# A change to a kernel

A Trainium2 kernel in Tile. Each change is traced through the code before it is run; then its result is given, and at the end why.

## The inputs

From the reference program:

~~~python
D_MODEL = 1024
BATCH = 1
SEQ = 256
DEPTH = 1
CHUNK = 64
Q_BLOCK = 128
SB_HEADS = 8
SB_HEAD_DIM = 64
SB_WIDTH = SB_HEADS * SB_HEAD_DIM
RW_HEADS = 8
RW_HEAD_DIM = 64
RW_WIDTH = RW_HEADS * RW_HEAD_DIM
W_LORA = 64
A_LORA = 64
G_LORA = 128
GN_EPS = RW_HEAD_DIM * 1e-5
N_BRANCH = 2
SB_COLS = 3 * SB_WIDTH
RW_COLS = 3 * RW_WIDTH + W_LORA + A_LORA + G_LORA
GATE_COLS = N_BRANCH * D_MODEL
IN_COLS = SB_COLS + RW_COLS + GATE_COLS
D_FF = ((8 * D_MODEL + 3 * 256 - 1) // (3 * 256)) * 256
RMS_EPS = 1e-6
MEM_LEN = 256
ATT_WIDTH = D_MODEL // 2
HEAD_DIM = 64
N_ATT_HEADS = ATT_WIDTH // HEAD_DIM
CONV_WIDTH = D_MODEL - ATT_WIDTH
CONV_K = 3
DILATED_PATTERNS = ((128, 1), (512, 4), (2048, 16))
N_MEM_HEADS = 4
MEM_HEAD_DIM = D_MODEL // N_MEM_HEADS
D_FF_2 = 4 * D_MODEL
NORM_EPS = 1e-6
NEG_INF = -1e30
IN_COLS_2 = 3 * ATT_WIDTH + 3 * CONV_WIDTH
_drawn_inputs = setup_inputs
def setup_inputs(seed=0):
    out = dict(first_inputs(seed))
    for name, value in second_inputs(seed + 1).items():
        if name != "x":
            out[name + "_2"] = value
    return out
def setup_inputs(seed=0):
    import zlib
    import numpy as np
    out = dict(_drawn_inputs(seed))
    spreads = {}
    factors = {'lnx_b': 4.558,
     'g_mix_2': 6.088,
     'g_attn_out_2': 8.0,
     'g_conv_out_2': 8.0,
     'g_xattn_2': 8.0,
     'g_mem_2': 8.0,
     'g_mlp_2': 7.439,
     'g_final_2': 2.725}
    for name, (base, spread) in spreads.items():
        noise = np.random.default_rng([zlib.crc32(name.encode()), seed]).standard_normal(out[name].shape)
        drawn = base * np.exp(spread * noise) if base else spread * noise
        out[name] = __import__('jax').numpy.asarray(drawn.astype(out[name].dtype))
    for name, factor in factors.items():
        out[name] = (out[name] * factor).astype(out[name].dtype)
    return out
~~~

## The kernel

This version passes the check below. Parts that the changes do not touch are left out, as marked.

~~~python
import math
from contextlib import ExitStack
import concourse.bass as bass
import concourse.tile as tile
from concourse import mybir
from concourse._compat import with_exitstack
F32 = mybir.dt.float32
F32R = mybir.dt.float32r
BF16 = mybir.dt.bfloat16
AF = mybir.ActivationFunctionType
ALU = mybir.AluOpType
AX = mybir.AxisListType
PSUM = bass.MemoryType.PSUM
DRAM = bass.MemoryType.DRAM
P = 128
T = 256
D = 1024
KC = D // P
# ... lines 19 to 24 stand in the diff
CH = 64
FF = 2816
NEG = -1e30
EPS = 1e-6
GN_EPS = HD * 1e-5
VECS = [
    ("norm_mix_pre", 8), ("b_gate", 16), ("mu_rw", 14), ("a0", 4), ("k_k", 4), ("k_a", 4),
    ("r_k", 4), ("lnx_w", 4), ("lnx_b", 4), ("norm_mix_post", 8), ("norm_ffn_pre", 8),
    ("norm_ffn_post", 8), ("g_mix_2", 8), ("conv_w_2", 12), ("g_attn_out_2", 4),
    ("g_conv_out_2", 4), ("g_xattn_2", 8), ("g_mem_2", 8), ("g_mlp_2", 8), ("g_final_2", 8),
]
VOFF = {}
_o = 0
for _n, _c in VECS:
    VOFF[_n] = _o
# ... lines 40 to 46 stand in the diff
COFF = {}
_o = 0
for _n, _c in CONSTS:
    COFF[_n] = (_o, _c)
    _o += _c
NCST = _o
NRES = COFF["eyeT"][0]
# ... lines 54 to 68 left out
class Net:
    def __init__(self, ctx, tc, io, dbg=None):
        self.tc, self.nc, self.io = tc, tc.nc, io
        self.dbg = dbg
        self.last_table = None
        self.queue, self.ready = [], []
        nc = self.nc
        pool = lambda name, bufs=1, **k: ctx.enter_context(tc.tile_pool(name=name, bufs=bufs, **k))
        self.keep = pool("keep")
# ... lines 78 to 89 stand in the diff
    def load_c(self, pool, name):
        o, w = COFF[name]
        t = pool.tile([P, w], F32, name=name)
        self.nc.scalar.dma_start(t, self.io["cst"][:, o:o + w])
        return t
    def v(self, name, i):
        o = VOFF[name] + i
        return self.vec[:, o:o + 1]
# ... lines 98 to 111 left out
    def plan(self, *items):
        for name, groups in items:
            per = -(-(WEIGHTS[name][0] // P) // KS)
            self.queue += [(name, g * per + b) for g in groups for b in range(per)]
    def fetch(self, ahead):
        while self.queue and len(self.ready) < ahead:
            name, i = self.queue.pop(0)
            self.ready.append((name, i, self.slab(name, i)))
    def slab(self, name, i):
# ... lines 121 to 123 left out
        raw = self.pr.tile([P, SW], F32, tag="wraw", name="wraw")
        hi = self.ph.tile([P, SW], F32R, tag="whi", name="whi")
        lo = self.pl.tile([P, SW], F32R, tag="wlo", name="wlo")
        nc.sync.dma_start(raw[:, :w], self.io[name][off:off + P * w].rearrange("(p n) -> p n", p=P))
# ... lines 128 to 132 left out
    def group(self, name, g, xh, xl, tok=False):
        per = -(-(WEIGHTS[name][0] // P) // KS)
        ps = self.pmm.tile([P, 2, T], F32, tag="mm", name="mm")
        for b in range(per):
            self.fetch(AHEAD)
            which, i, (hi, lo, k0, m) = self.ready.pop(0)
            assert (which, i) == (name, g * per + b), (which, i, name, g, b)
            for c in range(2):
                cc = slice(c * P, (c + 1) * P)
                for k in range(m):
                    for t, (w, a) in enumerate(((hi, xh), (hi, xl), (lo, xh))):
                        first = b == 0 and c == 0 and k == 0 and t == 0
                        last = b == per - 1 and c == 1 and k == m - 1 and t == 2
                        if tok:
                            lhsT, rhs = a[:, k0 + k, cc], w[:, k, :]
                        else:
                            lhsT, rhs = w[:, k, cc], a[:, k0 + k, :]
# ... lines 150 to 157 stand in the diff
        self.nc.scalar.copy(hi, src)
        self.nc.vector.tensor_sub(lo, src, hi.bitcast(F32))
    def rstd(self, pool, src, width, tag):
        acc = None
        for s in src:
# ... lines 163 to 180 stand in the diff
        return r
# ... lines 182 to 188 stand in the diff
        for s in src:
            acc = self.sumsq(pool, s, acc)
        self.nc.vector.tensor_add(acc[:, 0, :], acc[:, 0, :], acc[:, 1, :])
# ... lines 192 to 198 stand in the diff
            self.split(h, hi[:, 2 * i:2 * i + 2, :], lo[:, 2 * i:2 * i + 2, :])
def pairs(t):
    return [t[:, i:i + 2, :] for i in range(0, t.shape[1], 2)]
@with_exitstack
def network(ctx, tc, io, out, dbg=None):
# ... lines 204 to 211 stand in the diff
    nc.vector.memset(eps[:, 2:3], GN_EPS)
    nc.vector.memset(eps[:, 3:4], 10.0 * math.log(2.0))
# ... lines 214 to 220 stand in the diff
    for g in range(FF // 256):
        n.plan(("w_ffn_gate", [g]), ("w_ffn_up", [g]))
# ... lines 223 to 229 stand in the diff
    with ExitStack() as mid:
        mem = mid.enter_context(tc.tile_pool(name="mem", bufs=1, reuse_waits="tile"))
        kT = mem.tile([P, KC, T], F32, name="kT")
        vm = mem.tile([P, 2, D], F32, name="vm")
        kv = memory(n, mem, tmp, kT, vm)
        branch_add(n, tmp, mem, "w_o", n.xh, n.xl, "norm_mix_post")
        n.dump("x1", n.x.rearrange("p j c -> p (j c)"))
        kv(0, 1, 2)
        ffn(n, tmp)
        kv(3, 4, 5)
        hybrid(n, tmp)
# ... lines 241 to 251 stand in the diff
            return s4.tile([P, *(shape or (NP, T))], F32, tag="s4", name=name)
        def B(name, *shape):
            return b4.tile([P, *(shape or (NP, T))], F32, tag="b4", name=name)
        xin = [S("x0"), S("x1")]
# ... lines 256 to 270 stand in the diff
        r = n.rstd(tmp, xp, D, "rs")
        n.normed(tmp, xp, r, "norm_mix_pre", n.xh, n.xl)
        omu = one.tile([P, 14], F32, name="omu")
        o = VOFF["mu_rw"]
        nc.vector.tensor_scalar(omu, n.vec[:, o:o + 14], -1.0, 1.0, op0=ALU.mult, op1=ALU.add)
        pad = [one.tile([P, 2, T + 1], F32, name=f"pad{i}") for i in range(2)]
        for t in pad:
# ... lines 278 to 286 left out
        shifted(0, xs, 0)
        kf = S("k")
        shifted(1, kf, 0)
        shifted(2, kf, 2)
        n.table("sigmoid_and_others")
        n.act(xs[0:64, 0, :], xs[0:64, 0, :], AF.Tanh)
        sg = S("sg", 2, 512)
# ... lines 294 to 300 stand in the diff
        for i in range(2):
            ps = n.ax("apre")
            for c in range(2):
                j = 2 * i + c
                n.mm(ps[:, c * T:(c + 1) * T], lora[64:128, j * P:(j + 1) * P], xs[64:128, 0, :],
                     start=c == 0)
                n.act(aT[:, j, :], ps[:, c * T:(c + 1) * T], AF.Sigmoid, bias=n.v("a0", j))
        n.act(xs[:, 1, :], xs[:, 1, :], AF.Sigmoid)
        gT = S("g")
        for i in range(2):
            ps = n.ax("gpre")
            for c in range(2):
                j = 2 * i + c
                n.mm(ps[:, c * T:(c + 1) * T], gup[:, j * P:(j + 1) * P], xs[:, 1, :], start=c == 0)
# ... lines 315 to 321 stand in the diff
            ps = n.ax("cum")
            for c in range(2):
# ... lines 324 to 330 stand in the diff
                  scale=-lam)
        c16 = lambda t: t.rearrange("p j (c s) -> p (j c) s", s=CH)
        e5 = lambda e, h: e.rearrange("p (j h c) s -> p j h c s", h=2, c=2)[:, :, h]
        f5 = lambda t, h: t.rearrange("p j (h c s) -> p j h c s", h=2, s=CH)[:, :, h]
        Pex, Pin, Pend = EP[:, :, 0:CH], EP[:, :, 1:CH + 1], EP[:, :, CH:CH + 1]
        DP = one.tile([P, 2, NP, CH], F32, name="DP")
        for c in range(2):
            pe = EP.rearrange("p (j c) s -> p j c s", c=4)[:, :, 1 + c, CH:CH + 1]
            e64 = n.c("eye64").rearrange("p (o s) -> p o s", o=1).to_broadcast([P, NP, CH])
            nc.vector.tensor_mul(DP[:, c, :, :], e64, pe.to_broadcast([P, NP, CH]))
        kk = S("kk")
        for j in range(NP):
# ... lines 343 to 352 stand in the diff
            nc.vector.tensor_mul(kk[:, 2 * i:2 * i + 2, :], kk[:, 2 * i:2 * i + 2, :], cl)
        AR = [S(f"AR{h}", NP, 2, P) for h in range(2)]
        for h in range(2):
            nc.vector.tensor_mul(AR[h][:, :, 0, :].rearrange("p j (c s) -> p j c s", c=2),
                                 f5(kk, h), e5(Pex, h))
        nc.vector.tensor_mul(kk, kk, aT)
        nc.vector.tensor_mul(kk, kk, EN)
# ... lines 360 to 367 left out
        be, ke = S("be"), S("ke")
        pend = Pend.to_broadcast([P, 4 * NP, CH])
        nc.vector.tensor_mul(c16(be), c16(bt), pend)
        nc.vector.tensor_mul(c16(ke), c16(kap), pend)
        RX = [S(f"R{h}", NP, 2, P) for h in range(2)]
        BK = [S(f"BK{h}", NP, 2, P) for h in range(2)]
        for h in range(2):
            for q in range(2):
                ps = n.ax("tr")
                for i in range(2):
                    for k, src in enumerate((be, ke)):
                        nc.tensor.transpose(ps[:, (2 * i + k) * P:(2 * i + k + 1) * P],
                                            src[:, 2 * q + i, h * P:(h + 1) * P], n.c("ident"))
                nc.scalar.copy(BK[h][:, 2 * q:2 * q + 2, :, :],
                               ps.rearrange("p (i k s) -> p i k s", i=2, k=2))
            ps = n.ax("tr")
# ... lines 384 to 390 stand in the diff
            nc.vector.tensor_mul(AR[h][:, :, 1, :].rearrange("p j (c s) -> p j c s", c=2),
                                 f5(rT, h), e5(Pin, h))
        shifted(5, vT, 0)
        shifted(6, vT, 2)
        Vt = S("Vt", 2, NP, P)
        for h in range(2):
            ps = n.ax("tr")
            for j in range(NP):
                nc.tensor.transpose(ps[:, j * P:(j + 1) * P], vT[:, j, h * P:(h + 1) * P],
                                    n.c("ident"))
            nc.scalar.copy(Vt[:, h, :, :], ps.rearrange("p (j s) -> p j s", j=NP))
        bon = S("bon")
        for j in range(NP):
            nc.vector.scalar_tensor_tensor(bon[:, j, :], rT[:, j, :], n.v("r_k", j), k2[:, j, :],
                                           op0=ALU.mult, op1=ALU.mult)
        gb = S("gb")
        for i in range(2):
            ps = n.ax("bonus")
            n.mm(ps, n.c("blk"), bon[:, 2 * i:2 * i + 2, :])
            nc.vector.tensor_mul(gb[:, 2 * i:2 * i + 2, :], ps.rearrange("p (c t) -> p c t", c=2),
                                 vT[:, 2 * i:2 * i + 2, :])
        for j in range(NP):
# ... lines 413 to 419 stand in the diff
        scrM = dr.tile([2, NH, 4, 32, 32], F32, name="scrM")
        for h in range(2):
            for j in range(NP):
                psn = n.ax("nv")
                for r_ in range(2):
                    rr = slice(64 * r_, 64 * r_ + 64)
                    ar = AR[h][rr, j, :, :].rearrange("p a s -> p (a s)")
                    ps = n.ax("mgnh")
                    n.mm(ps[:, :T], bt[rr, j, h * P:(h + 1) * P], ar)
# ... lines 429 to 435 stand in the diff
                    n.mm(psn[rr, P:2 * P], vs, nh[:, 1, :], start=False)
                nc.scalar.copy(RX[h][:, j, 1, :], psn[:, 0:P])
                nc.scalar.copy(Y0[:, j, h * P:(h + 1) * P], psn[:, P:2 * P])
        qs, ks, vs_ = B("qs"), B("ks"), B("vs", 2, 512)
        for g in range(2):
            ps = n.group("w_sb", g, n.xh, n.xl)
            nc.scalar.activation(qs[:, 2 * g:2 * g + 2, :], ps, AF.Copy, scale=HD ** -0.5)
# ... lines 443 to 451 left out
                nc.sync.dma_start(scrM[h, :, b, :, :].rearrange("u i t -> i u t"), M[h][bb, :, bb])
        Q = S("Q", 32, 32)
        qf = Q.rearrange("p i t -> p (i t)")
        for e in range(2):
            nc.sync.dma_start(qf[64 * e:64 * e + 64], scrM.rearrange("h u b i t -> (h u b) (i t)"))
        nc.vector.memset(qf[:, 0:1024:33], 1.0)
        Ti = one.tile([P, 16, 32], F32, name="Ti")
# ... lines 459 to 465 stand in the diff
        scrT = dr.tile([2, NH, 4, 32, 32], F32, name="scrT")
        sT = scrT.rearrange("h u b (e i) t -> e (h u b) (i t)", e=2)
        for e in range(2):
            nc.sync.dma_start(sT[e], Ti[64 * e:64 * e + 64].rearrange("p c t -> p (c t)"))
        TT = [S(f"TT{h}", NH, P) for h in range(2)]
        low = n.c("low32").rearrange("p (o c) -> p o c", o=1).to_broadcast([P, NH, P])
        for h in range(2):
            nc.gpsimd.memset(TT[h], 0.0)
            for b in range(4):
# ... lines 475 to 481 stand in the diff
        nc.scalar.copy(sbm, sbf)
        idb = one.tile([P, P], BF16, name="idb")
        nc.scalar.copy(idb, n.c("ident"))
# ... lines 485 to 511 stand in the diff
        Sd = [one.tile([P, NP, P], F32, name=f"Sd{c}") for c in range(3)]
# ... lines 513 to 521 stand in the diff
                    u = 4 * q + i
# ... lines 523 to 534 stand in the diff
                src = px.rearrange("p (j r a s) -> p j r a s", j=2, r=2, a=2)
                for i in range(2):
                    for r_ in range(2):
                        (nc.scalar.copy if r_ else nc.vector.tensor_copy)(
                            X[:, 2 * q + i, :, 64 * r_:64 * r_ + 64], src[:, i, r_])
            pg = n.ax("pg")
            py = n.ax("pgu")
            for j in range(NP):
                for r_ in range(2):
                    rr = slice(64 * r_, 64 * r_ + 64)
                    g = G[h][:, 2 * j + r_, :]
# ... lines 546 to 552 stand in the diff
        def state(c, X, prev):
            h, cc = c // 2, slice(CH * (c % 2), CH * (c % 2) + CH)
            if prev is not None:
                pa = n.ax("pa")
                for j in range(NP):
                    n.mm(pa[:, j * P:(j + 1) * P], X[cc, j, 0, :], BK[h][cc, j, 0, :], start=j == 0)
                for r_ in range(2):
# ... lines 560 to 563 left out
            pb = n.ax("pb")
            for j in range(NP):
                o = pb[:, j * P:(j + 1) * P]
                n.mm(o, BK[h][cc, j, 1, :], Vt[cc, h, j, :], start=j == 0)
                n.mm(o, BK[h][cc, j, 0, :], X[cc, j, 1, :], start=False)
            if prev is not None:
                for j in range(NP):
                    n.mm(pb[:, j * P:(j + 1) * P], Ac[c - 1][:, j, :], prev[:, j, :], start=False)
# ... lines 572 to 574 left out
                    Sd[c][rr, :, rr], pb[rr, :].rearrange("p (j s) -> p j s", j=NP)[:, :, rr])
            return Sd[c]
        def outputs(h):
            cs = [c for c in (2 * h, 2 * h + 1) if c > 0]
            ps = n.ax("ys")
            w = len(cs) * CH
            tt = slice(cs[0] * CH, (h + 1) * P)
# ... lines 582 to 588 stand in the diff
        s1 = state(0, X0, None)
        s2 = state(1, X0, s1)
        outputs(0)
        X1 = solve(1)
        state(2, X1, s2)
        outputs(1)
        n.dump("Y", Y0.rearrange("p j c -> p (j c)"))
# ... lines 596 to 604 left out
        gates(0)
        gates(1)
        n.table("sigmoid_and_others")
        sig(0)
        sig(1)
        for g in range(4):
            ps = n.group("w_sb_out", g, sh, sl)
# ... lines 612 to 620 stand in the diff
            n.mm(ps, n.c("blk"), Y0[:, ii, :])
# ... lines 622 to 632 stand in the diff
            nc.vector.tensor_mul(yi, yi, gw[:, ii, :])
            nc.vector.tensor_add(yi, yi, gb[:, ii, :])
            n.split(yi, oh[:, ii, :], ol[:, ii, :])
        n.dump("o_rw", yc.rearrange("p j c -> p (j c)"))
        gates(2)
        gates(3)
        n.table("sigmoid_and_others")
        sig(2)
        sig(3)
        n.table("natural_log_exp_and_others")
# ... lines 643 to 649 stand in the diff
def branch_add(n, tmp, pool, w, hi, lo, gname):
    nc = n.nc
    f = pool.tile([P, KC, T], F32, tag="f", name="f")
    acc = None
    for g in range(4):
        ps = n.group(w, g, hi, lo)
        acc = n.sumsq(tmp, ps, acc)
        for c in range(2):
            nc.scalar.activation(f[:, 2 * g + c, :], ps[:, c, :], AF.Copy, scale=n.v(gname, 2 * g + c))
    r = n.rstd_of(tmp, acc, D, "rs").rearrange("p (o t) -> p o t", o=1).to_broadcast([P, 2, T])
# ... lines 660 to 666 left out
def ffn(n, tmp):
    nc, tc = n.nc, n.tc
    with tc.tile_pool(name="ffn", bufs=1, reuse_waits="tile") as pool:
        r = n.rstd(tmp, pairs(n.x), D, "rs")
        n.normed(tmp, pairs(n.x), r, "norm_ffn_pre", n.xh, n.xl)
        n.table("silu_and_others")
        fh = pool.tile([P, FF // P, T], F32R, name="fh")
# ... lines 674 to 683 stand in the diff
        branch_add(n, tmp, pool, "w_ffn_down", fh, fl, "norm_ffn_post")
    n.dump("x2", n.x.rearrange("p j c -> p (j c)"))
def memory(n, mem, tmp, kT, vm):
    nc = n.nc
    m = mem.tile([P, KC, T], F32, tag="f", name="mraw")
    nc.scalar.dma_start(m.rearrange("p c t -> p (c t)"), n.io["mem"])
    mh = mem.tile([P, KC, T], F32R, name="memh")
# ... lines 691 to 701 left out
def hybrid(n, tmp):
    nc, tc = n.nc, n.tc
    with ExitStack() as ctx:
        pool = ctx.enter_context(tc.tile_pool(name="hyb", bufs=1, reuse_waits="tile"))
# ... lines 706 to 719 left out
        at = pool.tile([P, NP, T], F32, name="at")
        dil = n.load_c(pool, "dil").rearrange("p (h s) -> p h s", h=2)
        for j in range(NP):
            po = n.ax("po")
            for r_ in range(2):
                rr = slice(64 * r_, 64 * r_ + 64)
                pz = n.ax("pz")
                n.mm(pz[:, 0:P], q[rr, j, 0:P], k[rr, j, 0:P])
                n.mm(pz[:, P:P + T], q[rr, j, P:T], k[rr, j, :], start=False)
                sc = tmp.tile([P, 384], F32, tag="t15", name="sc", bufs=5)
                st = tmp.tile([P, 8], F32, tag="st", name="st", bufs=4)
                w = tmp.tile([P, 384], F32, tag="t15", name="w", bufs=5)
                for h, cols in enumerate((slice(0, P), slice(P, P + T))):
                    nc.vector.tensor_tensor_reduce(
                        sc[:, cols], pz[:, cols], dil[:, h, :P * (h + 1)], 1.0, -NEG,
# ... lines 735 to 741 left out
                pt = n.ax("pt")
                nc.tensor.transpose(pt[:, 0:P], w[:, 0:P], n.c("ident"))
                nc.tensor.transpose(pt[:, P:T], w[:, P:T], n.c("ident"))
                nc.tensor.transpose(pt[:, T:T + P], w[:, T:T + P], n.c("ident"))
                wt = tmp.tile([P, 384], F32, tag="t15", name="wt2", bufs=5)
                nc.scalar.copy(wt, pt[:, :384])
                hc = slice((2 * j + r_) * 64, (2 * j + r_) * 64 + 64)
                n.mm(po[rr, 0:T], v[:, 0, hc], wt[:, 0:T])
                n.mm(po[rr, P:T], v[:, 1, hc], wt[:, T:384], start=False)
            nc.vector.tensor_copy(at[:, j, :], po[:, :T])
# ... lines 752 to 782 left out
def cross(n, tmp, kT, vm):
    nc, tc = n.nc, n.tc
    with ExitStack() as ctx:
        pool = ctx.enter_context(tc.tile_pool(name="xat", bufs=1, reuse_waits="tile"))
        acc = n.scaled(tmp, pairs(n.x), "g_xattn_2", n.xh, n.xl)
        pr = n.ax("rtok")
        for t in range(2):
            n.mm(pr[:, t:t + 1], acc[:, t * P:(t + 1) * P], n.ones[:, 0:1], start=t == 0)
        rt = pool.tile([P, 4], F32, name="rt")
        n.act(rt[:, 0:2], pr[:, 0:2], AF.Ln, bias=n.eps, scale=1.0 / D)
        n.act(rt[:, 0:2], rt[:, 0:2], AF.Exp, scale=-0.5)
        nc.vector.tensor_scalar(rt[:, 2:4], rt[:, 0:2], -1.0, None, op0=ALU.mult)
        oh = pool.tile([P, KC, T], F32R, name="xoh")
        ol = pool.tile([P, KC, T], F32R, name="xol")
        for h in range(4):
            q = pool.tile([P, 2, T], F32, tag="xq", name="xq", bufs=2)
            ps = n.group("w_q_mem_2", h, n.xh, n.xl)
            nc.scalar.activation(q, ps, AF.Copy, scale=-1.0 / 16.0)
            pz = n.ax("pz")
            for t in range(2):
                for c in range(2):
# ... lines 804 to 810 stand in the diff
            for t in range(2):
                n.act(w[:, t, :], pz[:, t * T:(t + 1) * T], AF.Exp, scale=rt[:, 2 + t:3 + t],
                      bias=st[:, t:t + 1],
                      accum_out=st[:, 2 + t:3 + t])
            nc.vector.reciprocal(st[:, 4:6], st[:, 2:4])
            for t in range(2):
                nc.vector.tensor_scalar(w[:, t, :], w[:, t, :], st[:, 4 + t:5 + t], None,
                                        op0=ALU.mult)
            pt = n.ax("pt")
            for s in range(2):
# ... lines 821 to 834 stand in the diff
    n.dump("x4", n.x.rearrange("p j c -> p (j c)"))
def mlp(n, tmp, out):
    nc, tc = n.nc, n.tc
    with ExitStack() as ctx:
        pool = ctx.enter_context(tc.tile_pool(name="mlp", bufs=1, reuse_waits="tile"))
# ... lines 840 to 846 stand in the diff
        ah = pool.tile([P, 32, T], F32R, name="ah")
# ... lines 848 to 856 stand in the diff
        y = pool.tile([P, KC, T], F32, name="y")
        acc = None
# ... lines 859 to 865 stand in the diff
            for c in range(2):
                nc.scalar.activation(y[:, 2 * g + c, :], t[:, c, :], AF.Copy,
                                     scale=n.v("g_final_2", 2 * g + c))
        r = n.rstd_of(tmp, acc, D, "rs").rearrange("p (o t) -> p o t", o=1).to_broadcast([P, 2, T])
        o = out.rearrange("(c p) t -> p c t", p=P)
        for i in range(0, KC, 2):
            nc.vector.tensor_mul(y[:, i:i + 2, :], y[:, i:i + 2, :], r)
            (nc.sync if i % 4 else nc.scalar).dma_start(o[:, i:i + 2, :], y[:, i:i + 2, :])
def constants():
    import numpy as np
    i = np.arange(P)
    f = np.float32
    c = {}
# ... lines 879 to 885 stand in the diff
    c["suffix"] = np.where(i[:, None] >= i[None, :], f(-1), f(0))
    c["negones"] = np.full((P, P), -1, f)
    tri = np.where(i[:, None] < i[None, :], f(0), f(NEG))
    c["sbmask"] = np.concatenate([tri, np.zeros((P, P), f), tri], 1)
    e = np.zeros((2, 16, 32), f)
    for a in range(2):
# ... lines 892 to 894 left out
    c["low32"] = (same & (i[:, None] // 32 != i[None, :] // 32)).astype(f)
# ... lines 896 to 898 left out
    n = ((t - s <= 128).astype(int) + ((t - s) % 4 == 0) + ((t - s) % 16 == 0)) * (s <= t)
    b = np.where(n > 0, -np.log(np.maximum(n, 1)), -NEG).astype(f)
    c["dil"] = b.reshape(2, P, T).transpose(1, 0, 2).reshape(P, 512)
    return np.ascontiguousarray(np.concatenate([c[k].reshape(P, w) for k, w in CONSTS], 1))
def arrays_of(inputs):
    import numpy as np
    g = {k: np.asarray(v) for k, v in inputs.items()}
# ... lines 906 to 914 left out
    a["vec"] = np.ascontiguousarray(np.concatenate([vecs[k].reshape(c, P).T for k, c in VECS], 1))
    a["cst"] = constants()
    a["lora"] = np.ascontiguousarray(np.concatenate([g["w_up"][0], g["a_up"][0]], 0))
    a["g_up"] = np.ascontiguousarray(g["g_up"][0])
    a["w0"] = np.ascontiguousarray(g["w0"][0])
# ... lines 920 to 933 left out
def kernel(**inputs):
# ... lines 935 to 938 left out
    arrays, io = {}, {}
    for name, a in arrays_of(inputs).items():
        arrays[f"in_{name}"] = a
        io[name] = nc.dram_tensor(f"in_{name}", a.shape, mybir.dt.from_np(a.dtype), kind="ExternalInput").ap()
    out = nc.dram_tensor("out_0", (D, T), F32, kind="ExternalOutput").ap()
    with tile.TileContext(nc) as tc:
        network(tc, io, out)
    r = run_bass_kernel_spmd(nc, [arrays], core_ids=[0])
    return np.ascontiguousarray(r.results[0]["out_0"].T).reshape(1, T, D)
~~~

## The check

Each version is built for the chip and then run in the instruction-level simulator with its race detector on. The run must end, and the outputs must be finite and agree with the reference within bounds. A version can fail by a data race, a semaphore race, a deadlock, NaN or inf, wrong values, a read of memory that it has not written, or a refusal by the build. The simulator fills memory that was never written with NaN and refuses most reads of bytes that still belong to an earlier tile. Tile gives a tile its slot at its first write; tiles of one tag take their slots in the order in which the code first writes them, while other ready work may be reordered; a deadlock over slots is found when the kernel is built.

## Change 1, to the kernel above

~~~diff
--- before.py
+++ after.py
@@ -19,6 +19,7 @@
 KS = 4
 SW = KS * 256
 AHEAD = 3
+T2 = 4
 HD = 64
 NH = 8
 NP = NH // 2
@@ -40,7 +41,7 @@
     _o += _c
 NVEC = _o
 CONSTS = [
-    ("ident", 128), ("blk", 128), ("tri", 128), ("wmask", 256),
+    ("ident", 128), ("blk", 128), ("wmask", 256),
     ("suffix", 128), ("negones", 128), ("low32", 128), ("eye64", 64),
     ("eyeT", 512), ("sbmask", 384), ("dil", 512),
 ]
@@ -78,12 +79,14 @@
         self.pr = pool("wraw", 3)
         self.ph = pool("whi", 4)
         self.pl = pool("wlo", 4)
-        self.pmm = pool("pmm", 3, space=PSUM)
-        self.pax = pool("pax", 5, space=PSUM)
         self.cst = self.keep.tile([P, NRES], F32, name="cst")
         self.vec = self.keep.tile([P, NVEC], F32, name="vec")
         self.xh = self.keep.tile([P, KC, T], F32R, name="xh")
         self.xl = self.keep.tile([P, KC, T], F32R, name="xl")
+    def psum(self, ctx, **bufs):
+        for k, b in bufs.items():
+            p = ctx.enter_context(self.tc.tile_pool(name=k, bufs=b, space=PSUM, reuse_waits="tile"))
+            setattr(self, "p" + k, p)
     def c(self, name):
         o, n = COFF[name]
         return self.cst[:, o:o + n]
@@ -150,8 +153,10 @@
                         self.nc.tensor.matmul(ps[:, c, :], lhsT, rhs, start=first, stop=last,
                                               skip_group_check=True)
         return ps
-    def ax(self, name="ax"):
+    def ax(self, name):
         return self.pax.tile([P, 512], F32, tag="ax", name=name)
+    def sx(self, name):
+        return self.psx.tile([P, 512], F32, tag="sx", name=name)
     def mm(self, out, lhsT, rhs, start=True, stop=True):
         self.nc.tensor.matmul(out, lhsT, rhs, start=start, stop=stop, skip_group_check=True)
     def split(self, src, hi, lo):
@@ -163,18 +168,18 @@
             acc = self.sumsq(pool, s, acc)
         return self.rstd_of(pool, acc, width, tag)
     def sumsq(self, pool, s, acc):
-        sq = pool.tile([P, 2, T], F32, tag="t2", name="sq", bufs=7)
+        sq = pool.tile([P, 2, T], F32, tag="t2", name="sq", bufs=T2)
         self.nc.scalar.activation(sq, s, AF.Square)
         if acc is None:
             return sq
-        a2 = pool.tile([P, 2, T], F32, tag="t2", name="sqa", bufs=7)
+        a2 = pool.tile([P, 2, T], F32, tag="t2", name="sqa", bufs=T2)
         self.nc.vector.tensor_add(a2, acc, sq)
         return a2
     def rstd_of(self, pool, acc, width, tag):
         ps = self.ax("ssum")
         self.nc.vector.tensor_add(acc[:, 0, :], acc[:, 0, :], acc[:, 1, :])
         self.mm(ps[:, :T], self.ones, acc[:, 0, :])
-        lg = pool.tile([P, T], F32, tag="t1", name="lg", bufs=6)
+        lg = pool.tile([P, T], F32, tag="t1", name="lg", bufs=1)
         r = pool.tile([P, T], F32, tag=tag, name=tag)
         self.act(lg, ps[:, :T], AF.Ln, bias=self.eps, scale=1.0 / width)
         self.act(r, lg, AF.Exp, scale=-0.5)
@@ -182,7 +187,7 @@
     def scaled(self, pool, src, gname, hi, lo):
         acc = None
         for i, s in enumerate(src):
-            h = pool.tile([P, 2, T], F32, tag="t2", name="nh", bufs=7)
+            h = pool.tile([P, 2, T], F32, tag="t2", name="nh", bufs=T2)
             for j in range(2):
                 self.nc.scalar.activation(h[:, j, :], s[:, j, :], AF.Copy, scale=self.v(gname, 2 * i + j))
             self.split(h, hi[:, 2 * i:2 * i + 2, :], lo[:, 2 * i:2 * i + 2, :])
@@ -192,7 +197,7 @@
         return acc[:, 0, :]
     def normed(self, pool, src, r, gname, hi, lo):
         for i, s in enumerate(src):
-            h = pool.tile([P, 2, T], F32, tag="t2", name="nh", bufs=7)
+            h = pool.tile([P, 2, T], F32, tag="t2", name="nh", bufs=T2)
             for j in range(2):
                 self.nc.vector.scalar_tensor_tensor(
                     h[:, j, :], s[:, j, :], self.v(gname, 2 * i + j), r, op0=ALU.mult, op1=ALU.mult)
@@ -204,8 +209,6 @@
     nc = tc.nc
     n = Net(ctx, tc, io, dbg)
     keep = n.keep
-    nc.scalar.dma_start(n.vec, io["vec"])
-    nc.scalar.dma_start(n.cst, io["cst"][:, :NRES])
     eps = keep.tile([P, 4], F32, name="eps")
     nc.vector.memset(eps[:, 0:1], EPS)
     nc.vector.memset(eps[:, 1:2], 1.0)
@@ -214,7 +217,6 @@
     n.ones = keep.tile([P, P], F32, name="ones")
     nc.vector.memset(n.ones, 1.0)
     n.eps, n.one, n.gneps, n.kkb = (eps[:, i:i + 1] for i in range(4))
-    tmp = ctx.enter_context(tc.tile_pool(name="tmp", bufs=1))
     n.plan(("w_rw", range(7)), ("w_sb", range(6)), ("w_gate", range(4)), ("w_sb_out", range(4)),
            ("w_gate", range(4, 8)), ("w_rw_out", range(4)), ("w_o", range(4)),
            ("w_kv_mem_2", range(3)))
@@ -223,7 +225,9 @@
     n.plan(("w_ffn_down", range(4)), ("w_kv_mem_2", range(3, 6)), ("w_in_2", range(12)),
            ("w_out_2", range(4)), ("w_kv_mem_2", range(6, 8)), ("w_q_mem_2", range(4)),
            ("w_o_mem_2", range(4)), ("w_up_2", range(16)), ("w_down_2", range(4)))
-    first(n, tmp)
+    first(n)
+    tmp = ctx.enter_context(tc.tile_pool(name="tmp", bufs=1, reuse_waits="tile"))
+    n.psum(ctx, mm=4, ax=4)
     res = ctx.enter_context(tc.tile_pool(name="res", bufs=1, reuse_waits="tile"))
     n.x = res.tile([P, KC, T], F32, name="x")
     nc.scalar.dma_start(n.x.rearrange("p c t -> p (c t)"), io["x"])
@@ -241,11 +245,13 @@
         kv(6, 7)
         cross(n, tmp, kT, vm)
     mlp(n, tmp, out)
-def first(n, tmp):
+def first(n):
     nc, tc = n.nc, n.tc
     with ExitStack() as ctx:
+        tmp = ctx.enter_context(tc.tile_pool(name="tmp1", bufs=1))
+        n.psum(ctx, mm=2, ax=3, sx=3)
         one = ctx.enter_context(tc.tile_pool(name="one", bufs=1))
-        s4 = ctx.enter_context(tc.tile_pool(name="s4", bufs=16))
+        s4 = ctx.enter_context(tc.tile_pool(name="s4", bufs=14))
         b4 = ctx.enter_context(tc.tile_pool(name="b4", bufs=7))
         dr = ctx.enter_context(tc.tile_pool(name="dr", bufs=1, space=DRAM))
         def S(name, *shape):
@@ -256,15 +262,16 @@
         for i in range(4):
             nc.sync.dma_start(xin[i // 2][:, 2 * (i % 2):2 * (i % 2) + 2, :].rearrange("p c t -> p (c t)"),
                               n.io["x"][:, i * 512:(i + 1) * 512])
-        nc.scalar.dma_start(n.vec, n.io["vec"])
-        nc.scalar.dma_start(n.cst, n.io["cst"][:, :NRES])
+        nc.sync.dma_start(n.vec, n.io["vec"])
+        n.fetch(AHEAD)
+        nc.sync.dma_start(n.cst, n.io["cst"][:, :NRES])
         lg = S("lg", 2, 512)
         lora, gup = lg[:, 0, :], lg[:, 1, :]
-        nc.scalar.dma_start(lora, n.io["lora"])
-        nc.scalar.dma_start(gup, n.io["g_up"])
+        nc.sync.dma_start(lora, n.io["lora"])
+        nc.sync.dma_start(gup, n.io["g_up"])
         wx = S("wx", 2, 512)
         w0b = wx[:, 0, :]
-        nc.scalar.dma_start(w0b, n.io["w0"].rearrange("(o f) -> o f", o=1).to_broadcast([P, 512]))
+        nc.sync.dma_start(w0b, n.io["w0"].rearrange("(o f) -> o f", o=1).to_broadcast([P, 512]))
         xs = wx[:, 1, :].rearrange("p (c t) -> p c t", c=2)
         n.table("natural_log_exp_and_others")
         xp = pairs(xin[0]) + pairs(xin[1])
@@ -294,7 +301,7 @@
         for h in range(2):
             ps = n.ax("wraw")
             n.mm(ps, xs[0:64, 0, h * P:(h + 1) * P], lora[0:64, :])
-            wr = tmp.tile([P, 512], F32, tag="t2", name="wr", bufs=7)
+            wr = tmp.tile([P, 512], F32, tag="c2", name="wr", bufs=3)
             nc.vector.tensor_add(wr, ps, w0b)
             n.act(sg[:, h, :], wr, AF.Sigmoid)
         aT = S("a")
@@ -315,7 +322,7 @@
             nc.scalar.copy(gT[:, 2 * i:2 * i + 2, :], ps.rearrange("p (c t) -> p c t", c=2))
         n.table("natural_log_exp_and_others")
         lam = -math.exp(-0.5)
-        EP = S("EP", 4 * NP, CH + 1)
+        EP = s4.tile([P, 4 * NP, CH + 1], F32, tag="rv", name="EP", bufs=3)
         nc.vector.memset(EP[:, :, 0:1], 1.0)
         EN = S("EN")
         for i in range(2):
@@ -324,7 +331,7 @@
                 for h in range(2):
                     j = 2 * i + c
                     n.mm(ps[:, c * T + h * P:c * T + (h + 1) * P], sg[:, h, j * P:(j + 1) * P],
-                         n.c("tri"), start=c == 0 and h == 0)
+                         n.c("wmask")[:, P:], start=c == 0 and h == 0)
             n.act(EP[:, 8 * i:8 * i + 8, 1:], ps.rearrange("p (c t) -> p c t", t=CH), AF.Exp,
                   scale=lam)
             n.act(EN[:, 2 * i:2 * i + 2, :], ps.rearrange("p (c t) -> p c t", c=2), AF.Exp,
@@ -343,10 +350,10 @@
             nc.scalar.activation(kk[:, j, :], kf[:, j, :], AF.Copy, scale=n.v("k_k", j))
         for i in range(2):
             ps = n.ax("kss")
-            ksq = tmp.tile([P, 2, T], F32, tag="t2", name="ksq", bufs=7)
+            ksq = tmp.tile([P, 2, T], F32, tag="c2", name="ksq", bufs=3)
             nc.scalar.activation(ksq, kk[:, 2 * i:2 * i + 2, :], AF.Square)
             n.mm(ps, n.c("blk"), ksq)
-            cl = tmp.tile([P, 2, T], F32, tag="t2", name="cl", bufs=7)
+            cl = tmp.tile([P, 2, T], F32, tag="c2", name="cl", bufs=3)
             nc.vector.tensor_scalar(cl, ps.rearrange("p (c t) -> p c t", c=2), 1e-24, None, op0=ALU.max)
             n.act(cl, cl, AF.Ln, scale=float(2 ** 20))
             n.act(cl, cl, AF.Exp, scale=-0.5, bias=n.kkb)
@@ -384,7 +391,7 @@
             for j in range(NP):
                 nc.tensor.transpose(ps[:, j * P:(j + 1) * P], AR[h][:, j, 0, :], n.c("ident"))
             nc.scalar.copy(RX[h][:, :, 0, :], ps.rearrange("p (j s) -> p j s", j=NP))
-        rT, vT = S("r"), S("v")
+        rT, vT = (s4.tile([P, NP, T], F32, tag="rv", name=k, bufs=3) for k in "rv")
         shifted(3, rT, 0)
         shifted(4, rT, 2)
         for h in range(2):
@@ -413,7 +420,10 @@
             nc.vector.scalar_tensor_tensor(gb[:, j, :], gb[:, j, :], n.v("lnx_b", j), gT[:, j, :],
                                            op0=ALU.add, op1=ALU.mult)
             nc.scalar.activation(gT[:, j, :], gT[:, j, :], AF.Copy, scale=n.v("lnx_w", j))
-        gw = gT
+        park = dr.tile([2, P, NP * T], F32, name="park")
+        flat = lambda t: t.rearrange("p j c -> p (j c)")
+        nc.sync.dma_start(park[0], flat(gT))
+        nc.sync.dma_start(park[1], flat(gb))
         M = [S(f"M{h}", NH, P) for h in range(2)]
         G = [S(f"G{h}", NH, P) for h in range(2)]
         Y0 = S("Y0")
@@ -429,7 +439,7 @@
                     n.mm(ps[:, T:], kap[rr, j, h * P:(h + 1) * P], ar, start=False)
                     nc.vector.tensor_mul(M[h][:, 2 * j + r_, :], ps[:, :P], n.c("wmask")[:, :P])
                     nc.vector.tensor_mul(G[h][:, 2 * j + r_, :], ps[:, P:T], n.c("wmask")[:, P:])
-                    nh = tmp.tile([P, 2, P], F32, tag="t1", name="nhm", bufs=6)
+                    nh = tmp.tile([P, 2, P], F32, tag="c1", name="nhm", bufs=3)
                     nc.vector.tensor_mul(nh.rearrange("p a s -> p (a s)"), ps[:, T:], n.c("wmask"))
                     vs = Vt[:, h, j, rr]
                     n.mm(psn[:, rr], nh[:, 0, :], vs, start=r_ == 0)
@@ -459,7 +469,7 @@
         o, w = COFF["eyeT"]
         nc.scalar.dma_start(Ti.rearrange("p c t -> p (c t)"), n.io["cst"][:, o:o + w])
         for t in range(1, 32):
-            pr = tmp.tile([P, 16, 32], F32, tag="t2", name="pr", bufs=7)
+            pr = tmp.tile([P, 16, 32], F32, tag="c2", name="pr", bufs=3)
             q = Q[:, 0:t + 1, t:t + 1].rearrange("p i o -> p o i").to_broadcast([P, 16, t + 1])
             nc.vector.tensor_mul(pr[:, :, :t + 1], Ti[:, :, :t + 1], q)
             nc.vector.tensor_reduce(Ti[:, :, t:t + 1], pr[:, :, :t + 1], axis=AX.X, op=ALU.add)
@@ -475,7 +485,7 @@
                 bb = slice(32 * b, 32 * b + 32)
                 nc.sync.dma_start(TT[h][bb, :, bb], scrT[h, :, b, :, :].rearrange("u i t -> i u t"))
             nc.vector.tensor_mul(M[h], M[h], low)
-        sbf = tmp.tile([P, 384], F32, tag="t15", name="sbf", bufs=5)
+        sbf = tmp.tile([P, 384], F32, tag="t15", name="sbf", bufs=4)
         o, w = COFF["sbmask"]
         nc.scalar.dma_start(sbf, n.io["cst"][:, o:o + w])
         sbm = one.tile([P, 384], BF16, name="sbm")
@@ -485,27 +495,27 @@
         sh = b4.tile([P, NP, T], F32R, tag="b4", name="sh")
         sl = b4.tile([P, NP, T], F32R, tag="b4", name="sl")
         for j in range(NP):
-            po = n.ax("po")
+            po = n.sx("po")
             for r_ in range(2):
                 rr = slice(64 * r_, 64 * r_ + 64)
-                pz = n.ax("pz")
+                pz = n.sx("pz")
                 n.mm(pz[:, 0:T], ks[rr, j, 0:P], qs[rr, j, :])
                 n.mm(pz[:, T:T + P], ks[rr, j, P:T], qs[rr, j, P:T], start=False)
                 n.mm(pz[:, :384], idb, sbm, start=False)
-                zm = tmp.tile([P, 384], F32, tag="t15", name="zm", bufs=5)
-                ab = tmp.tile([P, 384], F32, tag="t15", name="ab", bufs=5)
+                zm = tmp.tile([P, 384], F32, tag="t15", name="zm", bufs=4)
+                ab = tmp.tile([P, 384], F32, tag="t15", name="ab", bufs=4)
                 nc.scalar.activation(ab, pz[:, :384], AF.Abs)
                 n.act(ab, ab, AF.Exp, scale=-1.0)
                 n.act(ab, ab, AF.Ln, bias=n.one)
                 nc.vector.scalar_tensor_tensor(zm, pz[:, :384], 0.0, ab, op0=ALU.max, op1=ALU.add)
                 n.mm(pz[:, :384], n.c("suffix"), zm, start=False)
                 n.mm(pz[:, P:T], n.c("negones"), zm[:, T:384], start=False)
-                wt = tmp.tile([P, 384], F32, tag="t15", name="wt", bufs=5)
+                wt = ab
                 n.act(wt, pz[:, :384], AF.Exp)
                 hc = slice((2 * j + r_) * 64, (2 * j + r_) * 64 + 64)
                 n.mm(po[rr, 0:T], vs_[:, 0, hc], wt[:, 0:T])
                 n.mm(po[rr, P:T], vs_[:, 1, hc], wt[:, T:384], start=False)
-            of = tmp.tile([P, T], F32, tag="t1", name="of", bufs=6)
+            of = tmp.tile([P, T], F32, tag="sb1", name="of", bufs=1)
             nc.vector.tensor_copy(of, po[:, :T])
             n.dump(f"o_sb{j}", of)
             n.split(of, sh[:, j, :], sl[:, j, :])
@@ -513,9 +523,8 @@
         Ac = [one.tile([P, NP, P], F32, name=f"Ac{c}") for c in range(2)]
         for t in (*Sd, *Ac):
             nc.gpsimd.memset(t, 0.0)
-        RH = S("RH")
         def solve(h):
-            X = S(f"X{h}", NP, 2, P)
+            X = RX[h]
             for q in range(2):
                 px = n.ax("px")
                 for i in range(4):
@@ -523,12 +532,12 @@
                     n.mm(px[:, i * P:(i + 1) * P].rearrange("p (a s) -> p a s", a=2),
                          TT[h][:, u, :], RX[h][:, u // 2, :, 64 * (u % 2):64 * (u % 2) + 64],
                          start=i == 0)
-                x0 = tmp.tile([P, 4, P], F32, tag="t2", name="x0", bufs=7)
+                x0 = tmp.tile([P, 4, P], F32, tag="c2", name="x0", bufs=3)
                 nc.scalar.copy(x0.rearrange("p i s -> p (i s)"), px)
                 py = n.ax("py")
                 for i in range(4):
                     n.mm(py[:, i * P:(i + 1) * P], M[h][:, 4 * q + i, :], x0[:, i, :], start=i == 0)
-                y1 = tmp.tile([P, 4, P], F32, tag="t2", name="y1", bufs=7)
+                y1 = tmp.tile([P, 4, P], F32, tag="c2", name="y1", bufs=3)
                 nc.scalar.copy(y1.rearrange("p i s -> p (i s)"), py)
                 for i in range(4):
                     n.mm(px[:, i * P:(i + 1) * P], TT[h][:, 4 * q + i, :], y1[:, i, :], start=False)
@@ -546,7 +555,7 @@
                     n.mm(pg[rr, j * P:(j + 1) * P], X[:, j, 0, rr], g, start=j == 0)
                     n.mm(py[rr, j * P:(j + 1) * P], X[:, j, 1, rr], g, start=j == 0)
             hh = slice(h * P, (h + 1) * P)
-            nc.vector.tensor_sub(RH[:, :, hh], AR[h][:, :, 1, :],
+            nc.vector.tensor_sub(AR[h][:, :, 1, :], AR[h][:, :, 1, :],
                                  pg.rearrange("p (j s) -> p j s", j=NP))
             nc.vector.tensor_add(Y0[:, :, hh], py.rearrange("p (j s) -> p j s", j=NP), Y0[:, :, hh])
             return X
@@ -582,7 +591,7 @@
             for j in range(NP):
                 for i, c in enumerate(cs):
                     n.mm(ps[:, j * w + i * CH:j * w + (i + 1) * CH], Sd[c - 1][:, j, :],
-                         RH[:, j, c * CH:(c + 1) * CH], start=j == 0 and i == 0)
+                         AR[h][:, j, 1, (c % 2) * CH:(c % 2 + 1) * CH], start=j == 0 and i == 0)
             nc.vector.tensor_add(Y0[:, :, tt], ps[:, :NP * w].rearrange("p (j s) -> p j s", j=NP),
                                  Y0[:, :, tt])
         X0 = solve(0)
@@ -612,9 +621,11 @@
             o = gr[g // 2][:, 2 * (g % 2):2 * (g % 2) + 2, :]
             nc.vector.tensor_mul(o, ps, o)
         n.table("natural_log_exp_and_others")
-        yc = S("yc")
-        oh = s4.tile([P, NP, T], F32R, tag="s4", name="oh")
-        ol = s4.tile([P, NP, T], F32R, tag="s4", name="ol")
+        yc, gw, gb = S("yc"), S("gw"), S("gb")
+        nc.sync.dma_start(flat(gw), park[0])
+        nc.sync.dma_start(flat(gb), park[1])
+        oh = s4.tile([P, NP, T], F32R, tag="rv", name="oh", bufs=3)
+        ol = s4.tile([P, NP, T], F32R, tag="rv", name="ol", bufs=3)
         for i in range(2):
             ii = slice(2 * i, 2 * i + 2)
             ps = n.ax("mean")
@@ -622,11 +633,11 @@
             yi = yc[:, ii, :]
             nc.vector.scalar_tensor_tensor(yi, ps.rearrange("p (c t) -> p c t", c=2), -1.0 / HD,
                                            Y0[:, ii, :], op0=ALU.mult, op1=ALU.add)
-            sq = tmp.tile([P, 2, T], F32, tag="t2", name="ysq", bufs=7)
+            sq = tmp.tile([P, 2, T], F32, tag="c2", name="ysq", bufs=3)
             nc.scalar.activation(sq, yi, AF.Square)
             pv = n.ax("var")
             n.mm(pv, n.c("blk"), sq)
-            lv = tmp.tile([P, 2, T], F32, tag="t2", name="lgv", bufs=7)
+            lv = tmp.tile([P, 2, T], F32, tag="c2", name="lgv", bufs=3)
             n.act(lv, pv.rearrange("p (c t) -> p c t", c=2), AF.Ln, bias=n.gneps, scale=1.0 / HD)
             n.act(lv, lv, AF.Exp, scale=-0.5)
             nc.vector.tensor_mul(yi, yi, lv)
@@ -643,7 +654,7 @@
         for g in range(4):
             ps = n.group("w_rw_out", g, oh, ol)
             gg = slice(2 * (g % 2), 2 * (g % 2) + 2)
-            t = tmp.tile([P, 2, T], F32, tag="t2", name="mt", bufs=7)
+            t = tmp.tile([P, 2, T], F32, tag="t2", name="mt", bufs=T2)
             nc.vector.tensor_mul(t, ps, gr[2 + g // 2][:, gg, :])
             nc.vector.tensor_add(t, t, gr[g // 2][:, gg, :])
             n.split(t, n.xh[:, 2 * g:2 * g + 2, :], n.xl[:, 2 * g:2 * g + 2, :])
@@ -674,10 +685,10 @@
         fl = pool.tile([P, FF // P, T], F32R, name="fl")
         for g in range(FF // 256):
             pg = n.group("w_ffn_gate", g, n.xh, n.xl)
-            s = tmp.tile([P, 2, T], F32, tag="t2", name="s", bufs=7)
+            s = tmp.tile([P, 2, T], F32, tag="t2", name="s", bufs=T2)
             n.act(s, pg, AF.Silu)
             pu = n.group("w_ffn_up", g, n.xh, n.xl)
-            m = tmp.tile([P, 2, T], F32, tag="t2", name="m", bufs=7)
+            m = tmp.tile([P, 2, T], F32, tag="t2", name="m", bufs=T2)
             nc.vector.tensor_mul(m, pu, s)
             n.split(m, fh[:, 2 * g:2 * g + 2, :], fl[:, 2 * g:2 * g + 2, :])
         n.table("natural_log_exp_and_others")
@@ -804,7 +815,7 @@
                     n.mm(pz[:, t * T:(t + 1) * T], q[:, c, t * P:(t + 1) * P], kT[:, 2 * h + c, :],
                          start=t == 0 and c == 0)
             st = tmp.tile([P, 8], F32, tag="st", name="st", bufs=4)
-            w = tmp.tile([P, 2, T], F32, tag="t2", name="w", bufs=7)
+            w = tmp.tile([P, 2, T], F32, tag="t2", name="w", bufs=T2)
             nc.vector.tensor_reduce(st[:, 0:2], pz.rearrange("p (t s) -> p t s", t=2), axis=AX.X,
                                     op=ALU.min)
             nc.vector.tensor_mul(st[:, 0:2], st[:, 0:2], rt[:, 0:2])
@@ -821,14 +832,14 @@
                 for t in range(2):
                     nc.tensor.transpose(pt[:, s * T + t * P:s * T + (t + 1) * P],
                                         w[:, t, s * P:(s + 1) * P], n.c("ident"))
-            wt = tmp.tile([P, 2, T], F32, tag="t2", name="wt", bufs=7)
+            wt = tmp.tile([P, 2, T], F32, tag="t2", name="wt", bufs=T2)
             nc.scalar.copy(wt.rearrange("p s t -> p (s t)"), pt)
             po = n.ax("po")
             for c in range(2):
                 for s in range(2):
                     n.mm(po[:, c * T:(c + 1) * T], vm[:, s, h * 256 + c * P:h * 256 + (c + 1) * P],
                          wt[:, s, :], start=c == 0 and s == 0)
-            of = tmp.tile([P, 2, T], F32, tag="t2", name="of", bufs=7)
+            of = tmp.tile([P, 2, T], F32, tag="t2", name="of", bufs=T2)
             nc.vector.tensor_copy(of.rearrange("p c t -> p (c t)"), po)
             n.split(of, oh[:, 2 * h:2 * h + 2, :], ol[:, 2 * h:2 * h + 2, :])
         plain_add(n, tmp, "w_o_mem_2", oh, ol)
@@ -840,7 +851,7 @@
         acc = n.scaled(tmp, pairs(n.x), "g_mlp_2", n.xh, n.xl)
         ps = n.ax("ssum")
         n.mm(ps[:, :T], n.ones, acc)
-        lg = tmp.tile([P, T], F32, tag="t1", name="lg", bufs=6)
+        lg = tmp.tile([P, T], F32, tag="t1", name="lg", bufs=1)
         r2 = pool.tile([P, T], F32, name="r2")
         n.act(lg, ps[:, :T], AF.Ln, bias=n.eps, scale=1.0 / D)
         n.act(r2, lg, AF.Exp, scale=-1.0)
@@ -848,9 +859,9 @@
         al = pool.tile([P, 32, T], F32R, name="al")
         for g in range(16):
             ps = n.group("w_up_2", g, n.xh, n.xl)
-            a = tmp.tile([P, 2, T], F32, tag="t2", name="a", bufs=7)
+            a = tmp.tile([P, 2, T], F32, tag="t2", name="a", bufs=T2)
             nc.scalar.activation(a, ps, AF.Relu)
-            m = tmp.tile([P, 2, T], F32, tag="t2", name="m", bufs=7)
+            m = tmp.tile([P, 2, T], F32, tag="t2", name="m", bufs=T2)
             nc.vector.scalar_tensor_tensor(m, ps, 0.0, a, op0=ALU.max, op1=ALU.mult)
             n.split(m, ah[:, 2 * g:2 * g + 2, :], al[:, 2 * g:2 * g + 2, :])
         r2 = r2.rearrange("p (o t) -> p o t", o=1).to_broadcast([P, 2, T])
@@ -859,7 +870,7 @@
         for g in range(4):
             gg = slice(2 * g, 2 * g + 2)
             ps = n.group("w_down_2", g, ah, al)
-            t = tmp.tile([P, 2, T], F32, tag="t2", name="dn", bufs=7)
+            t = tmp.tile([P, 2, T], F32, tag="t2", name="dn", bufs=T2)
             nc.vector.tensor_mul(t, ps, r2)
             nc.vector.tensor_add(t, t, n.x[:, gg, :])
             acc = n.sumsq(tmp, t, acc)
@@ -879,7 +890,6 @@
     c["ident"] = np.eye(P, dtype=f)
     same = i[:, None] // 64 == i[None, :] // 64
     c["blk"] = same.astype(f)
-    c["tri"] = (same & (i[:, None] <= i[None, :])).astype(f)
     strict = same & (i[:, None] < i[None, :])
     incl = same & (i[:, None] <= i[None, :])
     c["wmask"] = np.concatenate([np.where(strict, f(-1), f(0)), incl.astype(f)], 1)
~~~

### Trace

1. Hunks in order. `T2 = 4` is new. `tri` leaves `CONSTS`. The `pmm`/`pax` pools move into `psum(ctx, **bufs)`. `ax` loses its default name and `sx` is added. Tag `t2` falls from 7 slots to 4, and `t1` becomes 1. Two early loads in `network` go. `tmp` opens after `first`, which gets its own `tmp1`, PSUM 2+3+3, and `s4` at 14 slots. Loads move to `nc.sync`, with a `fetch` between them. Tags `c2`, `c1`, `sb1`, `rv` appear. `EP`, `r`, `v`, `oh`, `ol` go to `rv` (3 slots). `gT` and `gb` are parked in DRAM. `wt = ab`, `X = RX[h]`, and `RH` is folded into `AR[h][:, :, 1, :]`. Matrix `c["tri"]` is removed.

2. Constants. `n.c("wmask")[:, P:]` must equal the old `tri`. The second half of `c["wmask"]` is `incl = same & (i[:, None] <= i[None, :])`, the same expression as the removed one. Offsets come from the loop over `CONSTS`, and `NRES = COFF["eyeT"][0]` = 128+128+256+128+128+128+64 = 960, matching the DMA `[:, :NRES]`. The `tri` used by `sbmask` is a local assigned just above it. Values agree.

3. Loads of `n.vec` and `n.cst`. With the two in `network` gone, who writes them first? `nc.sync.dma_start(n.vec, ...)` and `nc.sync.dma_start(n.cst, ...)` in `first` precede `n.normed` (vec) and every printed `n.c`. `n.ones` and `eps` are memset before. The early `n.fetch(AHEAD)` makes three slabs against raw 3, hi 4, lo 4; `group` later calls the same `fetch`, finds three ready and pops in the same order, so the assert holds.

4. PSUM. In `first` 2+3+3 = 8 banks of 2 KiB; afterwards 4+4 = 8, opened once the ExitStack of `first` has closed. Can three slots deadlock? For `nv`: first writes run `mgnh`0, `nv`, `mgnh`1, with at most two or three live. The fourth tile, the next j's `mgnh`0, takes `mgnh`0's slot, already read by the three multiplies. Attention on `sx`: pz0, po, pz1, then pz0' takes pz0's slot after its last Exp; po is freed by `tensor_copy(of, po[:, :T])`, which waits on nothing later. `solve`: px and py live together, then pg and pgu. Printed groups have one `mm` tile consumed before the next in `first`; `ffn` holds pg and pu, two of four. Hybrid holds pz, pt, po: three of four.

5. Tag `t2` with four slots. `sumsq` needs acc, sq, sqa. The worst spot is the end of `mlp`: at g=0 t0 and sq0; at g=1 live are sq0 (acc), t1, sq1, sqa1 = 4, with t0 freed by its two `y` activations. At g=3 sqa2, t3, sq3, sqa3 = 4. Exactly full, but each wait is for earlier readers only. In `cross`: w, wt, of. In `scaled` each `nh` is freed by its split. `t1` with one slot is written and read within `rstd_of`, and likewise within `mlp`. `c2` needs two of three everywhere printed.

6. Tag `s4`, 14 slots. Question: can the peak exceed 14? At `M0, G0, Y0, M1, G1` the live set is AR×2, RX×2, BK×2, Vt, bt, kap = 9, plus these five = 14. The others must have gone: be, ke end at the transposes, k2 at `bon`, bon at the bonus matmul, gT and gb at `nc.sync.dma_start(park[0], flat(gT))` and its pair. Those DMAs wait on the `lnx_b` and `lnx_w` loops, not on any M. So the park is what frees the slots, and no cycle forms. Where bt and kap get their tiles is left out (lines 360 to 367); two live tiles are all the printed uses show. Before that, at `gb`: g, bt, kap, k2, AR×2, RX×2, BK×2, Vt, bon, gb = 13. Then bt and kap end: 12 + Q = 13, TT0 = 14, and TT1 takes Q's slot when the Ti loop has read it. X0, X1 and RH are no longer allocated. At the end yc, gw, gb find the AR, RX, M and G slots free.

7. Tag `rv`. EP, r, v fill three. `oh` needs one back: EP's printed last readers are `pend` and `e5(Pin, h)`, r's are AR and bon, v's are Vt and gb, all long before `oh`. Lines 560 to 563 are left out, but they too precede `oh` and `ol`.

8. Park round trip. `park` is `[2, P, 1024]`, and `flat` gives `[P, 1024]`; the writes come after both multiplies, the reads `flat(gw), park[0]` and `flat(gb), park[1]` match by index. A DRAM tile from `dr` is tracked as `scrM` and `scrT` are. The Trainium skill (DMA: Bandwidth & Descriptors) says sharing a queue does not order a reading DMA after a writing one, so a semaphore is needed; Tile generates it from the access history. `gw` is first read in `tensor_mul(yi, yi, gw...)`, after its load.

9. `X = RX[h]` in place. At q=0 the reads are `RX[h][:, u // 2, ...]` for u=0..3, so j=0,1; the writes are `X[:, 2 * q + i]`, j=0,1, after px is complete. At q=1 both are j=2,3. No read of a j follows its overwrite with the old value expected. Later readers (`pg`, `state`) want X.

10. `AR` in place. `tensor_sub` has output equal to its first input exactly, same pattern, with pg the only PSUM input. The old values fed G earlier. In `outputs(h)`, c=1 gives `AR[0][:, j, 1, 64:128]`, formerly RH columns 64:128; c=2 gives `AR[1][..., 0:64]`, formerly 128:192; c=3 64:128, formerly 192:256. The mapping holds, and `solve(h)` runs before `outputs(h)`.

11. `wt = ab`. The old `ab` is read by the op producing `zm`; the `suffix` matmul reads `zm` and writes `pz`, which the Exp into `wt` reads. So the overwrite follows by data, and is tracked too. `t15` needs sbf, ab, zm: four slots suffice.

12. Space in bytes per partition during `first`. Keep: 3840+608+16384+32+512 = 21376. Weights: 11×4096 = 45056. s4: 14×4096+3×4160 = 69824. b4: 28672. `one`: omu 64, pads 2×2080, DP 2048, Ti 2048, sbm 768, idb 256, Sd and Ac 10240 = 19584. tmp1: t2 8192, t1 1024, rs 1024, c2 6144, c1 3072, t15 6144, sb1 1024 = 26624. Sum 211136 against about 212,800, so about 1,700 bytes are left. Compared with before: s4 +3264, tmp −2560, −128 for `st` and −1024 for `ra`, cst −512, so −960. Temporaries in left-out lines were counted in the old version as well. It fits on the printed lines.

13. Weighing. Every renamed buffer is written before its reads, the in-place rewrites keep their index ranges apart, and the slot counts close, two of them exactly full. The riskiest new access is the reload of `gw` and `gb` from `park`; it is closed by the tracked DRAM dependency after `dma_start(park[0], flat(gT))`. Residual risk lies in the exact 14 slots and the thin SBUF margin. The forecast is a pass.

Verdict before the run: it passes the check (chance of passing: 86 in 100).

### Result

The version passed the check.

## Why change 1 passed

A near version deadlocked:

~~~text
DeadlockException: Deadlock detected!
Tile G1_813 (needed by I-905, InstTensorTensor from kernel.py::439) is waiting for a slot of tag 's4' of pool 's4' (bufs=15); all of that tag's slots are held by AR0_453, AR1_454, BK0_471, BK1_472, EN_412, G0_812, M0_810, M1_811, R0_469, R1_470, Vt_777, Y0_814, g_400, gb_795, kk_430.
Tile whi_2598 (needed by I-2601, InstTensorCopy from kernel.py::131) is waiting for a slot of tag 'whi' (without tag= or offset=, a tile's tag is its name) of pool 'whi' (bufs=4); all of that tag's slots are held by whi_2454, whi_2484, whi_2526, whi_2562.
[cut]
~~~

From that version to this one (the hunks that bear on the fault; 4 others are left out):

~~~diff
--- before.py
+++ after.py
@@ -254,5 +252,5 @@
         n.psum(ctx, mm=2, ax=3, sx=3)
         one = ctx.enter_context(tc.tile_pool(name="one", bufs=1))
-        s4 = ctx.enter_context(tc.tile_pool(name="s4", bufs=15))
+        s4 = ctx.enter_context(tc.tile_pool(name="s4", bufs=14))
         b4 = ctx.enter_context(tc.tile_pool(name="b4", bufs=7))
         dr = ctx.enter_context(tc.tile_pool(name="dr", bufs=1, space=DRAM))
@@ -422,5 +421,8 @@
                                            op0=ALU.add, op1=ALU.mult)
             nc.scalar.activation(gT[:, j, :], gT[:, j, :], AF.Copy, scale=n.v("lnx_w", j))
-        gw = gT
+        park = dr.tile([2, P, NP * T], F32, name="park")
+        flat = lambda t: t.rearrange("p j c -> p (j c)")
+        nc.sync.dma_start(park[0], flat(gT))
+        nc.sync.dma_start(park[1], flat(gb))
         M = [S(f"M{h}", NH, P) for h in range(2)]
         G = [S(f"G{h}", NH, P) for h in range(2)]
@@ -522,7 +524,6 @@
         for t in (*Sd, *Ac):
             nc.gpsimd.memset(t, 0.0)
-        RH = S("RH")
         def solve(h):
-            X = S(f"X{h}", NP, 2, P)
+            X = RX[h]
             for q in range(2):
                 px = n.ax("px")
@@ -555,5 +556,5 @@
                     n.mm(py[rr, j * P:(j + 1) * P], X[:, j, 1, rr], g, start=j == 0)
             hh = slice(h * P, (h + 1) * P)
-            nc.vector.tensor_sub(RH[:, :, hh], AR[h][:, :, 1, :],
+            nc.vector.tensor_sub(AR[h][:, :, 1, :], AR[h][:, :, 1, :],
                                  pg.rearrange("p (j s) -> p j s", j=NP))
             nc.vector.tensor_add(Y0[:, :, hh], py.rearrange("p (j s) -> p j s", j=NP), Y0[:, :, hh])
@@ -591,5 +592,5 @@
                 for i, c in enumerate(cs):
                     n.mm(ps[:, j * w + i * CH:j * w + (i + 1) * CH], Sd[c - 1][:, j, :],
-                         RH[:, j, c * CH:(c + 1) * CH], start=j == 0 and i == 0)
+                         AR[h][:, j, 1, (c % 2) * CH:(c % 2 + 1) * CH], start=j == 0 and i == 0)
             nc.vector.tensor_add(Y0[:, :, tt], ps[:, :NP * w].rearrange("p (j s) -> p j s", j=NP),
                                  Y0[:, :, tt])
@@ -621,7 +622,9 @@
             nc.vector.tensor_mul(o, ps, o)
         n.table("natural_log_exp_and_others")
-        yc = S("yc")
-        oh = s4.tile([P, NP, T], F32R, tag="rv", name="oh", bufs=2)
-        ol = s4.tile([P, NP, T], F32R, tag="rv", name="ol", bufs=2)
+        yc, gw, gb = S("yc"), S("gw"), S("gb")
+        nc.sync.dma_start(flat(gw), park[0])
+        nc.sync.dma_start(flat(gb), park[1])
+        oh = s4.tile([P, NP, T], F32R, tag="rv", name="oh", bufs=3)
+        ol = s4.tile([P, NP, T], F32R, tag="rv", name="ol", bufs=3)
         for i in range(2):
             ii = slice(2 * i, 2 * i + 2)
~~~

The tightest place is `s4` with `bufs=14` while `M`, `G` and `Y0` are first written, in the order M0, G0, Y0, M1, G1. AR0, AR1, R0, R1, BK0, BK1, Vt and the two tiles read as `bt` and `kap` make 9; these five make exactly 14.

The deciding lines are `nc.sync.dma_start(park[0], flat(gT))` and its `gb` twin: they are the last readers of those slots and wait on no `M` or `G`. The values return in new slots through `S("gw"), S("gb")`.

The near version had `gw = gT` and kept `gb` until the late normalisation. Its message lists all 15 slots held, g_400 and gb_795 among them, with `G1_813` waiting. EN_412 and kk_430 are likely `kap` and `bt`. There `g` (as `gw`) and `gb` are last read in the late normalisation of `Y0`, which comes after `solve(1)` has read G1, so the cycle closes. The `whi` wait is likely a consequence.

At `solve` the count is 14 again: AR, RX, BK, M, G, TT in pairs, plus Vt and Y0. `X = RX[h]` and the in-place `AR[h][:, :, 1, :]` keep RH, X0 and X1 from asking for more.

The rule, from the stated checker and the message, is that a tile takes its slot at first write and a tag cannot exceed `bufs`.

On a chip. No chip run of this version is shown, and a pass in the simulator leaves that open.

The trace in hindsight. The forecast was right. Step 6 decided it: 9 + 5 = 14, with the park DMAs as what frees g and gb. The SBUF sum in step 12 is 211136 bytes, about 1,700 under about 212,800, as stated for the printed tiles.

Step 6 rested on left-out lines for the tiles of `bt` and `kap`; the near version's list, with only EN and kk unaccounted for, likely settles that as two. Steps 7 and 12 also leaned on left-out lines; the pass settles that slots and space sufficed. Step 8 took the tracking of the DRAM tile by likeness to `scrM`; the pass shows no race in the simulator. The trace named no second fault.

To carry over. When a pool loses slots, list the live tiles in first-write order at each peak, and find for every tile that must leave a last reader that does not wait on the tile wanting its slot; then recount after in-place reuse.
